# A change to a kernel

A Trainium2 kernel in raw Bass for eight cores. Each change is traced through the code before it is run; then its result is given, and at the end why.

## The inputs

From the reference program:

~~~python
D_MODEL = 1024
BATCH = 1
SEQ = 1024
DEPTH = 1
CHUNK = 64
PLE_DIM = 256
EPS = 1e-6
A_HEADS = 8
A_HEAD_DIM = 64
A_WIDTH = A_HEADS * A_HEAD_DIM
A_LOOKBACK = 8
A_BAND = A_LOOKBACK + 1
REL_CLIP = 128
N_REL = 2 * REL_CLIP + 1
B_HEADS = 4
B_KEY_DIM = 128
B_VAL_DIM = 128
B_QK_WIDTH = B_HEADS * B_KEY_DIM
B_V_WIDTH = B_HEADS * B_VAL_DIM
CONV_WIDTH = 4
B_CONV_CH = 2 * B_QK_WIDTH + B_V_WIDTH
D_FF = ((8 * D_MODEL // 3 + 255) // 256) * 256
N_BRANCH = 2
SPLIT_A = 3 * A_WIDTH
SPLIT_CONV = SPLIT_A + B_CONV_CH
SPLIT_Z = SPLIT_CONV + B_V_WIDTH
SPLIT_BETA = SPLIT_Z + B_HEADS
SPLIT_DECAY = SPLIT_BETA + B_HEADS
D_IN = SPLIT_DECAY + N_BRANCH * D_MODEL
kernel_name = "hybrid_chunked_attn_gated_deltanet_block"
_drawn_inputs = setup_inputs
def setup_inputs(seed: int = 0) -> dict:
    key = jax.random.key(seed)
    ks = jax.random.split(key, 24)
    f32 = jnp.float32
    def nrm(k, shape, scale):
        return jax.random.normal(k, shape, f32) * scale
    def gain(k, shape):
        return 1.0 + 0.1 * jax.random.normal(k, shape, f32)
    x = jax.random.normal(ks[0], (BATCH, SEQ, D_MODEL), f32)
    p = jax.random.normal(ks[1], (DEPTH, BATCH, SEQ, PLE_DIM), f32)
    g_mix = gain(ks[2], (DEPTH, D_MODEL))
    w_in = nrm(ks[3], (DEPTH, D_MODEL, D_IN), D_MODEL ** -0.5)
    conv_w = nrm(ks[4], (DEPTH, CONV_WIDTH, B_CONV_CH), CONV_WIDTH ** -0.5)
    a_log = jnp.log(jax.random.uniform(ks[5], (DEPTH, B_HEADS), f32, 1.0, 16.0))
    dt = jnp.exp(jax.random.uniform(ks[6], (DEPTH, B_HEADS), f32,
                                    np.log(1e-3), np.log(1e-1)))
    dt_bias = dt + jnp.log(-jnp.expm1(-dt))
    rel_bias = nrm(ks[7], (DEPTH, A_HEADS, N_REL), 0.1)
    w_onorm = gain(ks[8], (DEPTH, B_VAL_DIM))
    w_branch_a = nrm(ks[9], (DEPTH, A_WIDTH, D_MODEL), A_WIDTH ** -0.5)
    w_branch_b = nrm(ks[10], (DEPTH, B_V_WIDTH, D_MODEL), B_V_WIDTH ** -0.5)
    w_out = nrm(ks[11], (DEPTH, D_MODEL, D_MODEL), D_MODEL ** -0.5)
    g_ffn = gain(ks[12], (DEPTH, D_MODEL))
    w_gate_up = nrm(ks[13], (DEPTH, D_MODEL, 2 * D_FF), D_MODEL ** -0.5)
    w_down = nrm(ks[14], (DEPTH, D_FF, D_MODEL), D_FF ** -0.5)
    g_ple = gain(ks[15], (DEPTH, D_MODEL))
    w_ple_gate = nrm(ks[16], (DEPTH, D_MODEL, D_MODEL), D_MODEL ** -0.5)
    w_ple_proj = nrm(ks[17], (DEPTH, PLE_DIM, D_MODEL), PLE_DIM ** -0.5)
    g_final = gain(ks[18], (D_MODEL,))
    return {"x": x, "p": p, "g_mix": g_mix, "w_in": w_in, "conv_w": conv_w,
            "a_log": a_log, "dt_bias": dt_bias, "rel_bias": rel_bias, "w_onorm": w_onorm,
            "w_branch_a": w_branch_a, "w_branch_b": w_branch_b, "w_out": w_out,
            "g_ffn": g_ffn, "w_gate_up": w_gate_up, "w_down": w_down,
            "g_ple": g_ple, "w_ple_gate": w_ple_gate, "w_ple_proj": w_ple_proj,
            "g_final": g_final}
def setup_inputs(seed=0):
    import zlib
    import numpy as np
    out = dict(_drawn_inputs(seed))
    spreads = {}
    factors = {'rel_bias': 8.0, 'g_ple': 3.601}
    for name, (base, spread) in spreads.items():
        noise = np.random.default_rng([zlib.crc32(name.encode()), seed]).standard_normal(out[name].shape)
        drawn = base * np.exp(spread * noise) if base else spread * noise
        out[name] = __import__('jax').numpy.asarray(drawn.astype(out[name].dtype))
    for name, factor in factors.items():
        out[name] = (out[name] * factor).astype(out[name].dtype)
    return out
~~~

## The kernel

This version passes the check below. Parts that the changes do not touch are left out, as marked.

~~~python
# ... lines 1 to 3 stand in the diff
from contextlib import ExitStack
CORES, P, D = 8, 128, 1024
S = 1024
KT = D // P
HALF = KT // 2
TILES = S // P
OWN = S - P
A_HEADS, A_DIM, LOOKBACK, REL_CLIP, CHUNK = 8, 64, 8, 128, 64
PAIRS = A_HEADS // 2
# ... lines 13 to 16 left out
BANK = 512
B_HEADS, B_DIM, CONV = 4, 128, 4
# ... lines 19 to 21 left out
ROUNDS = TILES // 2
MATS = TILES * B_HEADS
# ... lines 24 to 28 left out
C_IDENT, C_ONES, C_CUM, C_MASK, C_ONORM, C_FOLD = 0, P, 2 * P, 3 * P, 4 * P, 5 * P
# ... lines 30 to 35 left out
N_PARAM = P_G8 + 8 * KT
THIRDS = ((0, OLD), (OLD, OLD + HALFW), (OLD + HALFW, S))
class Job:
    def __init__(self, kind, pieces, tokens=None, feature=None):
        self.kind, self.pieces, self.tokens, self.feature = kind, pieces, tokens, feature
# ... lines 41 to 66 left out
JOBS, N_EARLY = early_jobs()
Z_JOB = next(j for j, job in enumerate(JOBS) if job.kind == "z")
FIRST_MID = JOBS[Z_JOB].pieces[0][0]
# ... lines 70 to 96 left out
LATE, LATE_ORDER, N_BLOCKS = late_jobs(N_EARLY)
FIRST_LATE = LATE[("out", 0)].pieces[0][0]
N_WIDE = FIRST_MID
JOB_MARK, BLOCK_MARK, MARKED = {}, {}, set()
# ... lines 101 to 107 stand in the diff
    return LATE[name] if isinstance(name, tuple) else JOBS[name]
_last_use = {job_of(name).pieces[i][0]: (name, i) for name, i in _order}
# ... lines 110 to 119 left out
EARLY_RAW, WIDE_RAW, EARLY_W, MID_W, LATE_W = 2, 1 + TILES, 3, 4, 5
OLD_W = EARLY_W + MID_W + LATE_W
# ... lines 122 to 128 stand in the diff
for _n in range(N_WIDE + len(ONCE_AT), N_BLOCKS):
    RAW_SLOT.append(RAW + MORE_AT.index(_n) if _n in MORE_AT else _in_turn.pop(0))
    _in_turn.append(RAW_SLOT[_n])
def raw_slot(n):
    return RAW_SLOT[n]
# ... lines 134 to 149 left out
    last = before(w_slot, n)[0]
# ... lines 151 to 158 left out
RAW_BEFORE = [before(raw_slot, n) for n in range(N_BLOCKS)]
# ... lines 160 to 171 left out
def steps_of_pieces():
    steps = []
# ... lines 174 to 181 stand in the diff
            steps.append([(j, i) for i in range(KT)])
    gates = [(j, i) for j in range(Z_JOB + 1, len(JOBS)) for i in range(KT)]
# ... lines 184 to 189 left out
PIECES = steps_of_pieces()
ATTENTION0 = len(PIECES) - ATTENTION_SLOTS
ENDED = [[j for j, i in pieces if i == KT - 1] for pieces in PIECES]
# ... lines 193 to 203 left out
EMPTIED_BY_ACT = [job.kind in ("value", "z", "gate") for job in JOBS]
EMPTIED = [sum(1 for m in range(j + 1) if EMPTIED_BY_ACT[m] == EMPTIED_BY_ACT[j]) for j in range(len(JOBS))]
def end_of(j):
    return next((n for n, js in enumerate(ENDED) if j in js), -1)
# ... lines 208 to 212 left out
LEVELS0 = 37
RECURSION0 = LEVELS0 + 3
def stages():
    at = {}
    def put(step, name, n=0):
# ... lines 218 to 228 left out
    for h, step in enumerate(HEAD_STEPS):
# ... lines 230 to 240 left out
        step = TAPS_AT.get(f, end_of(j) + 1)
# ... lines 242 to 249 left out
    for step, count in SOLVES_AT.items():
# ... lines 251 to 269 left out
    last = c0 + 3 * (TILES - 1)
# ... lines 271 to 273 left out
    for n, step in enumerate((c0 + 10, c0 + 16, last + 3, ATTENTION0 - 1)):
# ... lines 275 to 298 left out
def raw_order():
    def freed(n):
# ... lines 301 to 307 stand in the diff
    return sorted(range(EARLY_RAW, first), key=lambda n: (freed(n), n)) + list(range(first, N_BLOCKS))
RAW_ORDER = raw_order()
def hybrid_block(nc, x_t, x_own, p_t, blocks, consts_d, params_d, gains_d, bias_d, out_d, gc_rows):
# ... lines 311 to 313 left out
    with ctx:
        BASE, K = 16512, 1024
        PAD = CONV - 1
        def at(name, shape, dt, offset):
            return nc.alloc_sbuf_tensor_at(name, shape, dt, offset=BASE + int(offset) + (64 if offset >= 104 * K else 0))
# ... lines 319 to 336 left out
        gcb = [at(f"gcb{n}", [P, TILES, P], f32, (114 + 4 * n) * K) for n in range(2)]
# ... lines 338 to 344 stand in the diff
        Tc = at("Tc", [P, MATS, SUB], f32, 114 * K)
        TTc = at("TTc", [P, MATS, SUB], f32, 203 * K)
# ... lines 347 to 352 left out
        R, w_, state, kept = four("R", 96), four("w_", 98), four("state", 22), four("kept", 102)
# ... lines 354 to 380 left out
        def tiny(name, n):
            off[0] += (n * 4 + 31) // 32 * 32
            return at(name, [P, n], f32, off[0] - (n * 4 + 31) // 32 * 32)
        params = tiny("params", N_PARAM)
        gates8 = tiny("gates8", TILES * 8)
        (sp_a, sp_b, beta, g_log, neg_gc, gam, ngam, kds, g_end, gdiff, gc_sb, lb, c_b, c_w, c_k, ss, ln_ss, rk, rinv
         ) = (tiny(n, MATS) for n in
              "sp_a sp_b beta g_log neg_gc gam ngam kds g_end gdiff gc_sb lb c_b c_w c_k ss ln_ss rk rinv".split())
        rate, ssq, ln_q, rq, gam_q, sso, ln_o, ro = (tiny(n, 4) for n in "rate ssq ln_q rq gam_q sso ln_o ro".split())
        nmax, row_sum, r_sum = tiny("nmax", 2), tiny("row_sum", 4), tiny("r_sum", 2)
        rstd_tok, neg_own = tiny("rstd_tok", 40), tiny("neg_own", 8)
        ssx, ss_eps, ln_x, rstd_x = tiny("ssx", 8), tiny("ss_eps", 4), tiny("ln_x", 4), tiny("rstd_x", 4)
# ... lines 393 to 399 stand in the diff
        def w_part(n, a):
            s = w_slot(n)
            if s < EARLY_W:
                return w_early[s][a][:, :]
            if s < EARLY_W + MID_W:
                s -= EARLY_W
                return h_new[:, a, 2 * s:2 * s + 2, 0:BANK]
            if s == OLD_W:
                return w_old[a][:, :]
            return w_late[s - EARLY_W - MID_W][a][:, :]
# ... lines 410 to 412 left out
        def raw_block(n):
            r = raw[raw_slot(n)][:, :]
            return r.rearrange("p (k n) -> p k n", k=2) if EARLY_W <= w_slot(n) < EARLY_W + MID_W else r
        ident = consts[:, C_IDENT:C_IDENT + P]
# ... lines 417 to 426 left out
        pair_b = ctx.enter_context(nc.psum_tensor("pair_b", [P, 2 * BANK], f32))
        acc = [acc2[:, n * BANK:(n + 1) * BANK] for n in range(2)]
        one = [one2[:, n * BANK:(n + 1) * BANK] for n in range(2)]
# ... lines 430 to 434 left out
        tok_ps, kk_ps = by_head(one2[:, :]), by_head(pair_b[:, :])
        turn_ps, state_ps = by_head(one[0]), by_head(one[1])
# ... lines 437 to 439 left out
        n64_ps = u64_ps = blocks_of(pair_b[:, 0:BANK], 64)
        def sem(name):
            return ctx.enter_context(nc.semaphore(name))
        def sems(names):
            return [sem(n) for n in names.split()]
# ... lines 445 to 451 stand in the diff
        bias_loaded = [sem(f"bias_loaded{n}") for n in range(A_HEADS // 2)]
        gc_stored = sem("gc_stored")
        hi_made, lo_made, multiplied, emptied_dve, emptied_act = sems(
            "hi_made lo_made multiplied emptied_dve emptied_act")
        h_hi_made, h_lo_made, sq_act, sq_added, sum_ready, rstd_made, rows_made, cols_ready, cols_read = sems(
            "h_hi_made h_lo_made sq_act sq_added sum_ready rstd_made rows_made cols_ready cols_read")
        wg_zeroed, wg_hi, wg_made, g8_ready = sems("wg_zeroed wg_hi wg_made g8_ready")
        rate_made, decay_in, decay_ln, g_made, gc_ready, gc_read, gct_ready, gct_made, gc_done, gdiff_made = sems(
            "rate_made decay_in decay_ln g_made gc_ready gc_read gct_ready gct_made gc_done gdiff_made")
        tap_made, conv_made, silu_made = sems("tap_made conv_made silu_made")
        tok_ready, kk_ready, squares_made, ss_made, r_made, cb_made, dec_made, kdec_made, aT_made, diag_made, ck_made = sems(
            "tok_ready kk_ready squares_made ss_made r_made cb_made dec_made kdec_made aT_made diag_made ck_made")
        tt_made, inv_made, spread_made, spread_pool, t64_made, n32_ready, ns32_made, u32_ready, t32_made, n64_ready, ns64_made, u64_ready, tt_final = sems(
            "tt_made inv_made spread_made spread_pool t64_made n32_ready ns32_made u32_ready t32_made n64_ready ns64_made u64_ready tt_final")
        v_ready, vtok_made, ks_ready, R_made, tr_ready, w_made, ds_ready, kept_made, state_made = sems(
            "v_ready vtok_made ks_ready R_made tr_ready w_made ds_ready kept_made state_made")
        kq_ready, q_made, pT_made, qs_ready, oq_made, gamq_made, o_made, o_inv_made, o_normed, yb_made = sems(
            "kq_ready q_made pT_made qs_ready oq_made gamq_made o_made o_inv_made o_normed yb_made")
        even_ready, sc_ready, sc_read, max_made, pr_made, prT_ready, prT_made, oa_ready, ya_made = sems(
            "even_ready sc_ready sc_read max_made pr_made prT_ready prT_made oa_ready ya_made")
        yT_ready, yT_hi, yT_lo, merged_made, mT_ready, mT_hi, mT_lo = sems(
            "yT_ready yT_hi yT_lo merged_made mT_ready mT_hi mT_lo")
        x_made, x_sq, xg_made, hT_ready, hT_hi, hT_lo, rstdx_made = sems(
            "x_made x_sq xg_made hT_ready hT_hi hT_lo rstdx_made")
        sil_made, hid_made, hidT_ready, hidT_hi, hidT_lo, p_hi, p_lo, sig_made, out_act, out_dve, merge_read, gate_made, z_made, quarter_ready = sems(
            "sil_made hid_made hidT_ready hidT_hi hidT_lo p_hi p_lo sig_made out_act out_dve merge_read gate_made z_made quarter_ready")
# ... lines 478 to 484 stand in the diff
        def make_lo(dve, n):
            dve.wait_ge(hi_made, n + 1)
            nc.vector.tensor_tensor(w_part(n, 1), raw_block(n), w_part(n, 0).bitcast(f32), ALU.subtract).then_inc(lo_made, 1)
        class Ahead:
            def __init__(self, make):
                self.make, self.next = make, 0
            def to(self, last):
                while self.next <= min(last, N_BLOCKS - 1):
                    self.make(self.next)
                    self.next += 1
# ... lines 495 to 498 left out
        def emptied(eng, j):
            eng.wait_ge(emptied_act if EMPTIED_BY_ACT[j] else emptied_dve, EMPTIED[j])
# ... lines 501 to 508 left out
        def half_of(c):
            return slice(c * BANK, (c + 1) * BANK)
        def col(a, t, h):
            return a[:, t * B_HEADS + h:t * B_HEADS + h + 1]
        def cols(a, t):
            return a[:, t * B_HEADS:(t + 1) * B_HEADS].unsqueeze(2).to_broadcast([P, B_HEADS, P])
        def of_head(a, h):
            return a[:, :].rearrange("p (t h) -> p h t", h=B_HEADS)[:, h, :]
# ... lines 517 to 522 left out
        def moved(buf, s):
            return buf[:, PAD - s:PAD - s + S].rearrange("p (t i) -> p t i", i=P)
        LOWER, UPPER = slice(0, 64), slice(64, P)
        block = ctx.enter_context(nc.Block())
        @block.sync
        def _(sp):
            sp.dma_start(params[:, :], params_d).then_inc(params_loaded, 16)
            sp.dma_start(raw[0][:, :], blocks[0]).then_inc(raw_loaded[0], 16)
            for k in range(KT):
                sp.dma_start(x_sb[:, k, :], x_t[k]).then_inc(x_loaded[k], 16)
            sp.dma_start(raw[1][:, :], blocks[1]).then_inc(raw_loaded[1], 16)
            sp.dma_start(consts[:, :], consts_d).then_inc(consts_loaded, 16)
            for n in RAW_ORDER:
                last = RAW_BEFORE[n][0]
                if n in MORE_AT:
                    s = MORE_AT.index(n)
                    if s == 5:
                        sp.wait_ge(yT_ready, 2)
# ... lines 541 to 547 stand in the diff
                        sp.wait_ge(spread_made, 1)
                        sp.wait_ge(spread_pool, ROUNDS - 1)
                    elif t == 0:
                        sp.wait_ge(tr_ready, 1)
                    else:
                        sp.wait_ge(R_made, t)
                    if t == TILES - 1:
                        sp.wait_ge(kq_ready, 1)
                else:
                    lo_wait(sp, last)
                sp.dma_start(raw[raw_slot(n)][:, :], blocks[n]).then_inc(raw_loaded[raw_slot(n)], 16)
            for c, made in ((0, out_act), (1, out_dve)):
                sp.wait_ge(made, 1)
                sp.dma_start(out_d[:, half_of(c)], out_sb[:, half_of(c)]).then_inc(out_stored, 16)
            sp.wait_ge(out_stored, 32)
        @block.gpsimd
        def _(pool):
            g = nc.gpsimd
            masks = consts_d[:, C_MASK:C_MASK + P].unsqueeze(1).to_broadcast([P, TILES, P])
            def load_mask(h):
                pool.dma_start(gcb[h % 2][:, :, :], masks).then_inc(mask_loaded[h % 2], 16)
            def add_gc(h):
                src = gc_rows.rearrange("(t h) i -> h t i", h=B_HEADS)[h].unsqueeze(0).to_broadcast([P, TILES, P])
                pool.wait_ge(mask_loaded[h % 2], 16 * (h // 2 + 1))
                pool.dma_start(gcb[h % 2][:, :, :], src, accum_op=ALU.add).then_inc(gcb_loaded[h % 2], 16)
            for step in range(ATTENTION0):
                for name, n in STAGES[step]:
                    if name == "gc":
                        pool.wait_ge(rstd_made, 1)
                        load_mask(0)
# ... lines 578 to 609 left out
        def _(act):
# ... lines 611 to 618 left out
            ahead = Ahead(lambda n: make_hi(act, n))
            def square_sums(src, scratch, sums):
                for h in range(B_HEADS):
                    A(scratch[:, h, :], src[:, h, :], ACT.Square, accum_out=sums[:, h:h + 1])
                act.drain()
            log_exp()
            act.wait_ge(params_loaded, 16)
            A(rate[:, :], params[:, P_ALOG:P_ALOG + B_HEADS], ACT.Exp).then_inc(rate_made, 1)
            act.wait_ge(wg_zeroed, 1)
            A(wg[:, :, 0:8], params[:, P_G8:].rearrange("p (k c) -> p k c", c=8), ACT.Copy).then_inc(wg_hi, 1)
            def square(k):
                A(sq[k][:, :], x_sb[:, k, :], ACT.Square).then_inc(sq_act, 1)
            ahead.to(0)
            for k in range(KT):
                act.wait_ge(x_loaded[k], 16)
                gain = params[:, P_GMIX + k:P_GMIX + k + 1]
                A(h_old[0][:, k, :], x_sb[:, k, 0:OLD], ACT.Copy, scale=gain).then_inc(h_hi_made, 1)
                A(h_new[:, 0, k, :], x_sb[:, k, OLD:S], ACT.Copy, scale=gain).then_inc(h_hi_made, 1)
                if k not in SQUARES_BY_DVE:
# ... lines 638 to 642 left out
            A(rstd[:, :], rstd[:, :], ACT.Exp, scale=-0.5).then_inc(rstd_made, 1)
            def silu(f):
                act.wait_ge(conv_made, CONV_FEATURES.index(f) + 1)
# ... lines 646 to 648 left out
            def empty(j):
                job_done(act, j)
                c = JOBS[j].feature
                if JOBS[j].kind == "value":
                    A(va_tok[:, c, :], bank_of(j), ACT.Copy, scale=rstd_tok[:, 8 * c:8 * c + 1]).then_inc(emptied_act, 1)
                elif c == 0:
                    log_exp()
                    A(z_sb[:, :], bank_of(j), ACT.Copy, scale=rstd_tok[:, 32:33])
                    A(z_unit[:, :], bank_of(j), ACT.Exp, scale=neg_own[:, 0:1]).then_inc(emptied_act, 1)
                else:
                    A(gate_sb[:, half_of(c - 1)], bank_of(j), ACT.Copy, scale=rstd_tok[:, 32:33]
                      ).then_inc(emptied_act, 1)
            def ended_before(step):
                if step:
                    return ENDED[step - 1]
# ... lines 664 to 670 stand in the diff
                        emptied(act, CONV_JOBS[LAST_THIRD[n] - 1])
                        A(kvb[:, 0:5, n, :], moved(convin[n % 2], 0)[:, 0:5, :], ACT.Copy, scale=tap(n, CONV - 1)
# ... lines 673 to 686 left out
                        A(lb[:, :], sp_a[:, :], ACT.Ln, bias=1.0)
                        A(sp_b[:, :], sp_b[:, :], ACT.Ln, bias=1.0).then_inc(decay_ln, 1)
                    if name == "cum":
                        log_exp()
                        act.wait_ge(gc_ready, 1)
                        A(gc_sb[:, :], one[1][:, 0:MATS], ACT.Copy).then_inc(gc_read, 1)
                        A(neg_gc[:, :], one[1][:, 0:MATS], ACT.Copy, scale=-1.0)
                        A(gam[:, :], one[1][:, 0:MATS], ACT.Exp).then_inc(gc_read, 1)
                        A(g_end[:, :], one[1][:, MATS:2 * MATS], ACT.Exp).then_inc(gc_read, 1)
                    if name == "gc":
                        act.wait_ge(gct_ready, 1)
                        A(gc_t[:, :], pair_b[0:MATS, 0:P], ACT.Copy).then_inc(gct_made, 1)
                        act.wait_ge(gct_made, 1)
                        act.dma_start(gc_rows, gc_t[:, :]).then_inc(gc_stored, 16)
# ... lines 701 to 703 left out
                    if name == "tok":
                        act.wait_ge(tok_ready, n + 1)
                        A(squared[:, :, :], tok_ps, ACT.Square).then_inc(squares_made, 1)
                    if name == "norm":
# ... lines 708 to 712 left out
                        A(of_head(rinv, n), of_head(ln_ss, n), ACT.Exp, scale=0.5).then_inc(r_made, 1)
                    if name == "prep":
                        log_exp()
                        act.wait_ge(gcb_loaded[n % 2], 16 * (n // 2 + 1))
# ... lines 717 to 727 left out
                    if name == "diag" and n == B_HEADS - 1:
                        act.wait_ge(aT_made, B_HEADS)
                        for q in range(4):
                            last = A(Lc[quarter(q), n::B_HEADS, :], aT_all[quarter(q), n::B_HEADS, quarter(q)], ACT.Copy)
# ... lines 732 to 738 stand in the diff
                        A(Ns32[quarter(1), :, :], n32_ps[0][quarter(1), :, :], ACT.Copy)
                        A(Ns32[quarter(3), :, :], n32_ps[1][quarter(3), :, :], ACT.Copy).then_inc(ns32_made, 1)
# ... lines 741 to 746 left out
                    if name == "n64":
                        act.wait_ge(n64_ready, n + 1)
                        A(Ns64[UPPER, :, :], n64_ps[UPPER, :, :], ACT.Copy).then_inc(ns64_made, 1)
                    if name == "u64":
                        act.wait_ge(u64_ready, n + 1)
                        A(aT_all[LOWER, mats(n), UPPER], u64_ps[LOWER, :, :], ACT.Copy).then_inc(tt_final, 1)
# ... lines 753 to 757 left out
                    if name == "tr" and 1 <= n < TILES - 1:
                        act.wait_ge(state_made, n)
                        for h in range(B_HEADS):
                            last = A(kept[:, h, :], state[:, h, :], ACT.Copy, scale=col(g_end, n, h))
                        last.then_inc(kept_made, 1)
# ... lines 763 to 769 stand in the diff
                        A(rq[:, :], ln_q[:, :], ACT.Exp, scale=-0.5).then_inc(q_made, 1)
                    if name == "qs":
# ... lines 772 to 775 left out
                        last.then_inc(oq_made, 1)
                    if name == "bias":
# ... lines 778 to 783 stand in the diff
                        act.wait_ge(o_made, 1)
                        log_exp()
                        square_sums(o_sb, oq, sso)
# ... lines 787 to 798 stand in the diff
                if u < A_HEADS:
# ... lines 800 to 804 left out
                if u == A_HEADS - 1:
                    act.wait_ge(yT_ready, 1)
                    A(yT[1][0][:, :, :], by_head(pair_a[:, half_of(1)]), ACT.Copy).then_inc(yT_hi, 1)
                if 1 <= u <= A_HEADS:
# ... lines 809 to 811 left out
                    A(prT[1 - u % 2][:, :], pair_b[:, 0:WINDOW], ACT.Copy).then_inc(prT_made, 1)
                if u == 2:
                    A(z_unit[:, :], z_unit[:, :], ACT.Ln, bias=1.0)
                    act.drain()
                    A(z_unit[:, :], z_unit[:, :], ACT.Exp, scale=-1.0).then_inc(z_made, 1)
# ... lines 817 to 919 left out
            A(rstd_x[:, 2:3], ln_x[:, 2:3], ACT.Exp, scale=-0.5).then_inc(rstdx_made, 1)
            act.drain()
            act.wait_ge(xg_made, 5)
            A(out_sb[:, half_of(0)], xg[:, half_of(0)], ACT.Copy, scale=rstd_x[:, 2:3]).then_inc(out_act, 1)
        @block.vector
        def _(dve):
            V = nc.vector
            TTs, STT, TS = V.tensor_tensor, V.scalar_tensor_tensor, V.tensor_scalar
            ahead = Ahead(lambda n: make_lo(dve, n))
            V.memset(wg[:, :, :].bitcast(f32), 0.0).then_inc(wg_zeroed, 1)
            V.memset(first_ones[:, :], 1.0)
            dve.wait_ge(params_loaded, 16)
# ... lines 932 to 934 left out
            def add_squares(n):
                a, b, by_act = SQUARE_SUMS[n]
                dve.drain()
                dve.wait_ge(sq_act, by_act)
                TTs(sq[a][:, :], sq[a][:, :], sq[b][:, :], ALU.add).then_inc(sq_added, 1)
            ahead.to(0)
            for k in range(KT):
                gain = params[:, P_GMIX + k:P_GMIX + k + 1]
                dve.wait_ge(h_hi_made, 2 * k + 1)
                STT(h_old[1][:, k, :], x_sb[:, k, 0:OLD], gain, h_old[0][:, k, :].bitcast(f32), ALU.mult, ALU.subtract
                    ).then_inc(h_lo_made, 1)
# ... lines 946 to 969 left out
            def empty(j):
                job, f = JOBS[j], JOBS[j].feature
                job_done(dve, j)
                src, norm = bank_of(j)[:, :job.width], rstd[:, job.tokens[0]:job.tokens[1]]
                if job.kind == "conv":
                    buf = convin[f % 2]
                    TTs(buf[:, PAD + job.tokens[0]:PAD + job.tokens[1]], src, norm, ALU.mult).then_inc(emptied_dve, 1)
                elif job.kind == "key":
                    TTs(ka[:, f, window(job.tokens)], src, norm, ALU.mult).then_inc(emptied_dve, 1)
                else:
                    more = bank_of(j)[:, job.width:2 * job.width]
                    if job.kind == "conv_q":
                        f -= FEATS
                        dst = cq[:, :]
                        dve.drain()
                    else:
                        dst = qa[:, f, :]
                    V.tensor_copy(dst, more)
                    dve.drain()
                    TTs(dst, src, dst, ALU.add).then_inc(emptied_dve, 1)
                    if job.kind == "query":
                        dve.drain()
                        TTs(dst, dst, norm, ALU.mult)
# ... lines 993 to 1005 left out
            def biased(h):
                dve.wait_ge(sc_ready, h // 2 + 1)
                dve.wait_ge(bias_loaded[h // 2], 16)
                if h >= 2:
                    dve.wait_ge(pr_made, h - 1)
                STT(sc[h % 2][:, :], four_banks[:, SCORES_AT[h % 2]:SCORES_AT[h % 2] + WINDOW], A_DIM ** -0.5, bias[:, h, :], ALU.mult, ALU.add
                    ).then_inc(sc_read, 1)
                dve.drain()
                V.tensor_reduce(nmax[:, h % 2:h % 2 + 1], sc[h % 2][:, :], AX.X, ALU.max, negate=True).then_inc(max_made, 1)
# ... lines 1015 to 1017 left out
            for step in range(ATTENTION0):
                if step < RECURSION0:
                    ahead.to(weights_by(step - 1))
                for name, n in STAGES[step]:
# ... lines 1022 to 1045 left out
                    if name == "ends":
                        dve.wait_ge(gc_read, 3)
                        TTs(gdiff[:, :], one[1][:, MATS:2 * MATS], gc_sb[:, :], ALU.subtract).then_inc(gdiff_made, 1)
# ... lines 1049 to 1051 left out
                    if name == "ss":
                        dve.wait_ge(squares_made, n + 1)
                        V.tensor_reduce(of_head(ss, n), squared[:, :, :], AX.X, ALU.add).then_inc(ss_made, 1)
                    if name == "kdec":
                        dve.wait_ge(gc_done, 1)
                        dve.wait_ge(r_made, n + 1)
                        TTs(of_head(c_b, n), of_head(lb, n), of_head(ln_ss, n), ALU.subtract).then_inc(cb_made, 1)
                        TTs(of_head(c_w, n), of_head(beta, n), of_head(rk, n), ALU.mult)
                        last = TTs(of_head(c_k, n), of_head(kds, n), of_head(rk, n), ALU.mult)
                        if n == B_HEADS - 1:
# ... lines 1062 to 1068 stand in the diff
                        dve.wait_ge(kk_ready, n + 1)
                        TTs(aT_all[:, n::B_HEADS, :], kk_ps, gcb[n % 2][:, :, :], ALU.mult).then_inc(aT_made, 1)
# ... lines 1071 to 1107 left out
                    if name == "pq":
# ... lines 1109 to 1115 left out
                        TTs(gam_q[:, :], gam[:, (TILES - 1) * B_HEADS:], rq[:, :], ALU.mult).then_inc(gamq_made, 1)
# ... lines 1117 to 1121 left out
                    if name == "onorm":
                        dve.wait_ge(o_inv_made, 1)
                        for h in range(B_HEADS):
                            last = STT(o_sb[:, h, :], o_sb[:, h, :], ro[:, h:h + 1], onorm, ALU.mult, ALU.mult)
# ... lines 1126 to 1131 stand in the diff
                ahead.to(weights_by(step - 1))
                for j in ENDED[step]:
                    if not EMPTIED_BY_ACT[j]:
                        empty(j)
            def gated_b(c):
                job_done(dve, ("branch_b", c))
# ... lines 1138 to 1144 stand in the diff
                if u >= 2:
                    v = u - 2
# ... lines 1147 to 1238 left out
            TTs(xg[:, half_of(0)], x_res[:, half_of(0)], gains[2][:, half_of(0)], ALU.mult).then_inc(xg_made, 1)
            for q in range(2):
# ... lines 1241 to 1243 left out
                TTs(xg[:, cols_of], x_res[:, cols_of], gains[2][:, cols_of], ALU.mult).then_inc(xg_made, 1)
# ... lines 1245 to 1248 left out
        def _(pe):
            mm, tr = nc.tensor.matmul, nc.tensor.transpose
# ... lines 1251 to 1254 left out
            FIRST_LO = PASSES[1:]
            def piece(j, i, passes=PASSES):
                job = JOBS[j]
                n, part, k = job.pieces[i]
                first, end = i == 0, i == len(job.pieces) - 1
                if first or job.pieces[i - 1][0] != n:
                    lo_wait(pe, n)
                if first and ON_BANK_BEFORE[j] is not None:
                    emptied(pe, ON_BANK_BEFORE[j])
                if first and j == VALUE_JOBS[1]:
                    pe.wait_ge(kdec_made, B_HEADS)
# ... lines 1266 to 1285 left out
            def gates(k, a):
                first, end = k + a == 0, k == KT - 1 and a == 1
                mm(one2[:, 0:OLD], wg[:, k, :], h_old[a][:, k, :], start=first, stop=False)
                mm(one2[:, OLD:BANK], wg[:, k, :], h_new[:, a, k, 0:BANK - OLD], start=False, stop=end)
                return mm(one2[:, BANK:S], wg[:, k, :], h_new[:, a, k, BANK - OLD:], start=first, stop=end)
            for k in range(KT):
                for j in range(FIRST_JOBS):
                    w = w_part(0, 0)[:, k * P:(k + 1) * P]
                    if k == 0:
                        pe.wait_ge(hi_made, 1)
                    pe.wait_ge(h_hi_made, 2 * k + (1 if j == 0 else 2))
                    h = h_old[0][:, k, :] if j == 0 else h_new[:, 0, k, window(JOBS[j].tokens)]
                    mm(bank_of(j)[:, :JOBS[j].width], w, h, start=(k == 0), stop=False)
# ... lines 1299 to 1311 left out
            def heads(out, left, right, ready):
                for h in range(B_HEADS):
                    last = mm(out[:, h, :], left(h), right(h), start=True, stop=True)
                last.then_inc(ready, 1)
# ... lines 1316 to 1335 left out
            for step in range(ATTENTION0):
                for place, (name, n) in enumerate(STAGES[step]):
                    if name == "cols":
                        pe.wait_ge(consts_loaded, 16)
# ... lines 1340 to 1345 left out
                    if name == "cum":
                        pe.wait_ge(g_made, 1)
                        mm(one[1][:, 0:MATS], cum, g_log[:, :], start=True, stop=True)
                        mm(one[1][:, MATS:2 * MATS], ones, g_log[:, :], start=True, stop=True).then_inc(gc_ready, 1)
                    if name == "gc":
                        pe.wait_ge(gc_read, 1)
                        tr(pair_b[0:MATS, 0:P], gc_sb[:, :], ident).then_inc(gct_ready, 1)
                    if name == "tok":
                        pe.wait_ge(silu_made, n + 1)
                        if n:
                            pe.wait_ge(kdec_made, n)
# ... lines 1357 to 1426 left out
                    if name == "tr":
                        pe.wait_ge(tt_final, n // 2 + 1)
# ... lines 1429 to 1431 left out
                        else:
                            pe.wait_ge(vtok_made, 1)
                            emptied(pe, VALUE_JOBS[-1])
                            heads(state_ps, lambda h: aT_all[:, h, :], lambda h: kvb[:, 0, h, :], tr_ready)
# ... lines 1436 to 1442 stand in the diff
                    if name == "kq":
                        pe.wait_ge(silu_made, len(CONV_FEATURES))
                        pe.wait_ge(tt_final, ROUNDS)
# ... lines 1446 to 1457 left out
            def stream(name, x, out, start=0, end=None, begins=True, ends=True):
                pieces = LATE[name].pieces
# ... lines 1460 to 1563 left out
            pieces = LATE[("ple", 1)].pieces
# ... lines 1565 to 1600 left out
def kernel(**inputs):
# ... lines 1602 to 1623 left out
    blocks = np.concatenate([x.reshape(-1, P, 2 * BANK) for x in parts]).astype(f, copy=False)
# ... lines 1625 to 1627 left out
    params = np.zeros((P, N_PARAM), f)
# ... lines 1629 to 1657 left out
    aps.append(nc.dram_tensor("gc_rows", (TILES * B_HEADS, P), mybir.dt.float32, kind="Internal").ap())
# ... lines 1659 to 1661 left out
~~~

## The check

Each version is built for the chip and then run in the instruction-level simulator with its race detector on. The run must end, and the outputs must be finite and agree with the reference within bounds. A version can fail by a data race, a semaphore race, a deadlock, NaN or inf, wrong values, a read of memory that it has not written, or a refusal by the build. The simulator fills memory that was never written with NaN and refuses most reads of bytes that still belong to an earlier tile. The race detector takes semaphore waits and drains, with what follows from them, as order. Queue order serves between TensorE's matmuls and transposes, except in the row-tile case below; on another engine it does not order a compute instruction's write after an earlier compute instruction's read, whatever the distance. It also counts as data races, when nothing orders them, two engines on one PSUM bank and 32-partition quadrant, reads included; two matmuls from different row tiles of one tiling mode into one bank and quadrant; and two Pool instructions in which different Q7 cores both read or both write the same 16 partitions, the cores being counted from each operand's start partition. A wait on an engine's compute instruction covers its earlier compute instructions. Most reads of SBUF or PSUM bytes last written under another tensor's name are refused, padding included.

## Change 1, to the kernel above

~~~diff
--- before.py
+++ after.py
@@ -1,3 +1,4 @@
+import itertools
 import numpy as np
 import concourse.bass as bass
 from concourse import mybir
@@ -101,7 +102,8 @@
 _count = 0
 VALUE_JOBS = [j for j, job in enumerate(JOBS) if job.kind == "value"]
 _order = [(j, i) for j in range(VALUE_JOBS[0]) for i in range(KT)]
-_order += [(j, i) for i in range(KT) for j in VALUE_JOBS]
+VALUE_ORDER = [(j, i) for i in range(KT - 2) for j in VALUE_JOBS] + [(j, i) for j in VALUE_JOBS for i in (KT - 2, KT - 1)]
+_order += VALUE_ORDER
 _order += [(j, i) for j in range(VALUE_JOBS[-1] + 1, len(JOBS)) for i in range(KT)]
 _order += [(name, i) for name, start, end in LATE_ORDER for i in range(start, end)]
 def job_of(name):
@@ -122,7 +124,8 @@
 FIRST_OLD = 2 * B_HEADS
 RAW = EARLY_RAW + WIDE_RAW
 MORE_AT = tuple(FIRST_LATE + n for n in (4,5,6,9,10,16))
-ONCE_AT = (N_WIDE, N_WIDE + 1)
+ONCE_AT = tuple(range(N_WIDE, N_WIDE + 6))
+IN_LEVELS = 3
 ONCE = RAW + len(MORE_AT)
 RAW_SLOT = [n % EARLY_RAW for n in range(N_WIDE)] + [ONCE + s for s in range(len(ONCE_AT))]
 _in_turn = [(EARLY_RAW + s) % RAW for s in range(RAW)]
@@ -174,8 +177,8 @@
     for j in range(FIRST_JOBS, Z_JOB + 1):
         if JOBS[j].kind == "value":
             if j == VALUE_JOBS[0]:
-                for i in range(KT):
-                    steps += [[(v, i) for v in VALUE_JOBS[:2]], [(v, i) for v in VALUE_JOBS[2:]]]
+                ends = list(itertools.accumulate([2, 3] * (KT - 2) + [3, 3, 2, 2]))
+                steps += [VALUE_ORDER[a:b] for a, b in zip([0] + ends, ends)]
         elif JOBS[j].kind in ("key", "z"):
             steps += [[(j, i) for i in range(HALF)], [(j, i) for i in range(HALF, KT)]]
         else:
@@ -301,7 +304,8 @@
         if n < N_WIDE:
             return next(s for s in range(len(PIECES)) if weights_by(s - 1) >= n - EARLY_RAW)
         if n in ONCE_AT:
-            return LEVELS0 + 9
+            i = ONCE_AT.index(n) - IN_LEVELS
+            return LEVELS0 + 9 if i < 0 else RECURSION0 + 3 * (2 * i + 1) + 3
         t = raw_slot(n) - EARLY_RAW - 1
         return LEVELS0 + 8 if t < 0 else RECURSION0 + 3 * t + (0 if t else 2)
     first = N_WIDE + WIDE_RAW + len(ONCE_AT)
@@ -338,7 +342,7 @@
         dec7 = at("dec7", [P, B_HEADS, P], f32, 122 * K)
         squared = at("squared", [P, TILES, P], f32, 124 * K)
         aT_all = at("aT_all", [P, MATS, P], f32, 128 * K)
-        kdec_all = at("kdec_all", [P, B_HEADS, TILES, P], f32, 144 * K)
+        kdec_all = at("kdec_all", [P, TILES, B_HEADS, P], f32, 144 * K)
         Lc = at("Lc", [P, MATS, SUB], f32, 203 * K)
         Y = at("Y", [P, SUB, SUB], f32, 118 * K)
         solved = at("solved", [P, 256], f32, 124 * K)
@@ -393,7 +397,7 @@
         assert off[0] <= 171 * K
         raw = [at(f"raw{s}", [P, 1024], f32, (171 + 4 * s) * K) for s in range(EARLY_RAW)]
         raw += [at(f"raw{EARLY_RAW + s}", [P, 1024], f32, (60 + 4 * s if s else 203) * K) for s in range(WIDE_RAW)]
-        raw += [at(f"raw{RAW + s}", [P, 1024], f32, o * K) for s, o in enumerate((128, 132, 136, 8, 12, 124, 114, 118))]
+        raw += [at(f"raw{RAW + s}", [P, 1024], f32, o * K) for s, o in enumerate((128, 132, 136, 8, 12, 124, 114, 118, 124, 144, 148, 152))]
         w_early = [[at(f"w{s}_{n}", [P, 1024], f32r, (179 + 8 * s + 4 * n) * K) for n in range(2)] for s in range(EARLY_W)]
         w_old = [at(f"wo{n}", [P, 1024], f32r, 4 * n * K) for n in range(2)]
         w_late = [[at(f"wl{s}_{n}", [P, 1024], f32r, (24 + 20 * n + 4 * s) * K) for n in range(2)] for s in range(LATE_W)]
@@ -445,7 +449,8 @@
         params_loaded, consts_loaded, own_loaded, p_loaded, out_stored = sems(
             "params_loaded consts_loaded own_loaded p_loaded out_stored")
         x_loaded = [sem(f"x_loaded{k}") for k in range(KT)]
-        raw_loaded = [sem(f"raw_loaded{s}") for s in range(RAW + len(MORE_AT) + len(ONCE_AT))]
+        raw_loaded = [sem(f"raw_loaded{s}") for s in range(RAW + len(MORE_AT))]
+        raw_loaded += raw_loaded[RAW:RAW + len(ONCE_AT)]
         mask_loaded = [sem(f"mask_loaded{s}") for s in range(2)]
         gain_loaded = [sem(f"gain_loaded{n}") for n in range(3)]
         gcb_loaded = [sem(f"gcb_loaded{s}") for s in range(2)]
@@ -478,7 +483,7 @@
         def lo_wait(eng, n):
             eng.wait_ge(lo_made, n + 1)
         def make_hi(act, n):
-            act.wait_ge(raw_loaded[raw_slot(n)], 16 * (RAW_BEFORE[n][1] + 1))
+            act.wait_ge(raw_loaded[raw_slot(n)], 16 * (RAW_BEFORE[n][1] + (2 if n in MORE_AT else 1)))
             if W_BEFORE[n] is not None:
                 act.wait_ge(multiplied, mark_before(n))
             nc.scalar.activation(w_part(n, 0), raw_block(n), ACT.Copy).then_inc(hi_made, 1)
@@ -541,7 +546,11 @@
                     else:
                         sp.wait_ge(sc_read, (4, 4, 5, A_HEADS, A_HEADS)[s])
                 elif n in ONCE_AT:
-                    sp.wait_ge(tt_final, ROUNDS)
+                    i = ONCE_AT.index(n) - IN_LEVELS
+                    if i < 0:
+                        sp.wait_ge(tt_final, ROUNDS)
+                    else:
+                        sp.wait_ge(ds_ready, 2 * i + 2)
                 elif last is None:
                     t = raw_slot(n) - EARLY_RAW - 1
                     if t < 0:
@@ -664,7 +673,7 @@
                 return range(FIRST_JOBS)
             for step in range(ATTENTION0):
                 for j in ended_before(step):
-                    if j in VALUE_JOBS[:3]:
+                    if j == VALUE_JOBS[3]:
                         empty(j)
                 for name, n in STAGES[step]:
                     if name == "tap":
@@ -732,7 +741,7 @@
                         last.then_inc(diag_made, 1)
                         act.wait_ge(ck_made, 1)
                         for t in range(TILES):
-                            last = A(kdec_all[:, n, t, :], tok_ps[:, t, :], ACT.Copy, scale=col(c_k, t, n))
+                            last = A(kdec_all[:, t, n, :], tok_ps[:, t, :], ACT.Copy, scale=col(c_k, t, n))
                         last.then_inc(kdec_made, 1)
                     if name == "n32":
                         act.wait_ge(n32_ready, n + 1)
@@ -763,7 +772,7 @@
                     if name == "kq":
                         act.wait_ge(kq_ready, 1)
                         log_exp()
-                        lo_wait(act, ONCE_AT[-1])
+                        lo_wait(act, ONCE_AT[1])
                         square_sums(q_ps, oq, ssq)
                         A(ln_q[:, :], ssq[:, :], ACT.Ln, bias=eps_col)
                         act.drain()
@@ -778,6 +787,7 @@
                         act.wait_ge(tr_ready, (3, 5, TILES, TILES)[n])
                         if n == A_HEADS // 2 - 1:
                             act.wait_ge(ds_ready, TILES - 1)
+                            lo_wait(act, ONCE_AT[IN_LEVELS])
                         two = slice(2 * n, 2 * n + 2)
                         act.dma_start(bias[:, two, :], bias_d[:, two, :]).then_inc(bias_loaded[n], 16)
                     if name == "osum":
@@ -787,12 +797,15 @@
                         A(ln_o[:, :], sso[:, :], ACT.Ln, bias=eps_col, scale=1.0 / B_DIM)
                         act.drain()
                         A(ro[:, :], ln_o[:, :], ACT.Exp, scale=-0.5).then_inc(o_inv_made, 1)
+                for j in ENDED[step]:
+                    if j in VALUE_JOBS[:3]:
+                        empty(j)
                 ahead.to(weights_by(step))
                 for j in ended_before(step - 2) if step > 1 else ():
                     if JOBS[j].kind == "conv_q":
                         silu(JOBS[j].feature)
                 for j in ended_before(step):
-                    if EMPTIED_BY_ACT[j] and j not in VALUE_JOBS[:3]:
+                    if EMPTIED_BY_ACT[j] and j not in VALUE_JOBS[:4]:
                         empty(j)
             log_exp()
             for u in range(ATTENTION_SLOTS):
@@ -1062,7 +1075,7 @@
                             last.then_inc(ck_made, 1)
                             continue
                         dve.drain()
-                        TTs(kdec_all[:, n, :, :], tok_ps, of_head(c_k, n).unsqueeze(2).to_broadcast([P, TILES, P]), ALU.mult
+                        TTs(kdec_all[:, :, n, :], tok_ps, of_head(c_k, n).unsqueeze(2).to_broadcast([P, TILES, P]), ALU.mult
                             ).then_inc(kdec_made, 1)
                     if name == "prep":
                         dve.wait_ge(dec_made, n + 1)
@@ -1126,6 +1139,7 @@
                         last.then_inc(o_normed, 1)
                     if name == "score":
                         biased(0)
+                        biased(1)
                 for j in ENDED[step - 1] if step else ():
                     if JOBS[j].kind == "conv_q":
                         finish_query(j)
@@ -1138,7 +1152,7 @@
                 dve.wait_ge(gate_made, c + 1)
                 TTs(prod[c][:, :], acc[c][:, :], gate_sb[:, half_of(2 + c)], ALU.mult).then_inc(merge_read, 1)
             for u in range(ATTENTION_SLOTS):
-                if u + 1 < A_HEADS:
+                if 2 <= u + 1 < A_HEADS:
                     biased(u + 1)
                 if u == ATTENTION_SLOTS - 1:
                     gated_b(0)
@@ -1436,7 +1450,7 @@
                     if name == "ds":
                         pe.wait_ge(w_made, n + 1)
                         if n < TILES - 1:
-                            heads(state_ps, lambda h: kdec_all[:, h, n, :], lambda h: w_[:, h, :], ds_ready)
+                            heads(state_ps, lambda h: kdec_all[:, n, h, :], lambda h: w_[:, h, :], ds_ready)
                         else:
                             pe.wait_ge(pT_made, 1)
                             heads(state_ps, lambda h: pT[:, h, :], lambda h: w_[:, h, :], ds_ready)
~~~

### Trace

1. The diff, hunk by hunk.
- `itertools` is imported.
- `VALUE_ORDER` reorders the value pieces: K pieces 0 to 5 interleave over the jobs, then pieces 6 and 7 run job by job.
- `ONCE_AT` grows from 2 to 6 blocks, with `IN_LEVELS = 3`.
- `steps_of_pieces` cuts `VALUE_ORDER` with `ends`.
- `freed` gets new steps for the once-blocks.
- `kdec_all` becomes [P, TILES, B_HEADS, P]; its two writes and its `ds` read follow.
- `raw` gains buffers at 124, 144, 148 and 152 K.
- `raw_loaded` of the once-slots aliases that of the `MORE_AT` slots, whose wait becomes 32.
- SP waits for `tt_final` or `ds_ready` on once-blocks.
- ACT empties value jobs 0 to 2 at the end of their step, and job 3 at the start of the next.
- `kq` waits for `ONCE_AT[1]`; bias load 3 also waits for `ONCE_AT[3]`.
- `biased(1)` moves from u = 0 into stage `score`.

2. Value cutting. `[:2]` and `[2:]` with cuts 2 and 3 mean five value jobs, v0 to v4, so 40 pieces. `ends` sums 6 × 5 + 3 + 3 + 2 + 2 = 40 over 16 steps, and the old loop also gave 16. The last four steps hold v0.6, v0.7, v1.6; then v1.7, v2.6, v2.7; then v3; then v4. `_order` uses the same list, so the multiplication marks and the execution agree. Each job still meets its K pieces in ascending order, so its start and stop pieces stay first and last.

3. Does `emptied_act` still count in job order? Calling those four steps a, b, c and d: v0 is emptied at the end of a, v1 and v2 at the end of b, v3 at the start of d, and v4 at the end of d+1 through `j not in VALUE_JOBS[:4]`. The order is 0, 1, 2, 3, 4, which `EMPTIED[j]` assumes.

4. Can ACT block by waiting in step b for pieces of step b? Those pieces need hi and lo parts. ACT ran `ahead.to(weights_by(step - 1))` at the end of the previous step. DVE runs the same bound before its own `ENDED[step]` empties, so for DVE's empties to complete the bound must already cover the pieces of that step. The stage work of the step comes earlier in ACT's program. No cycle shows.

5. Slots. RAW = 2 + 9 = 11, `MORE_AT` takes 11 to 16, and once-blocks take 17 to 22. The offsets tuple has 12 entries, so slot 17 is 114 K, 18 is 118 K, 19 is 124 K, and 20 to 22 are 144, 148 and 152 K. Each is 4 KiB.

6. The shared semaphore: can a once-wait of 16 be met by a `MORE_AT` DMA? Once-block s must already be converted on ACT when `MORE_AT` block s is issued. SP waits for `sc_read` 4, 4, 5, 8, 8 there, and for `yT_ready` 2 at s = 5. `sc_read` 4 comes from `biased(3)`, which waits for `pr_made` 2, made by ACT in its attention loop. The once-blocks are the first six mid blocks. With two K pieces each, the eight z pieces take four and the first gate job takes the next two. ACT's preparation of these comes in its earlier loop, so 16 has been consumed before the second DMA. `RAW_BEFORE[n][1]` is 0 for the used-once `MORE_AT` slots, so the 32 = 16 × 2 requires both loads. The Trainium skill page on DMA warns that two DMAs in flight on one semaphore can mix their counts; here they are never in flight together.

7. `kdec_all` bytes. One t holds 4 × 128 × 4 = 2 KiB. Slot 20 covers t = 0, 1; slot 21 t = 2, 3; slot 22 t = 4, 5. SP waits for `ds_ready` 2, 4 and 6, that is, after `ds` 0..1, 0..3 and 0..5. Each `ds` reads only `kdec_all[:, n, h, :]`, and the `heads` increment sits on the last matmul, which completes in order. The writes came before those reads through `kdec_made`. The old head-major layout would have kept every slab alive; the new one closes this. t = 6, at 156 K, is untouched.

8. Layout of the writers: ACT writes `[:, t, n, :]` from `tok_ps[:, t, :]`. DVE writes `[:, :, n, :]`, [P, 8, 128] with step 512, from one PSUM input and one SBUF scalar broadcast. Both are legal, and both agree with the read.

9. Bias overlap. The waits of the loads (`tr_ready` 3, 5, 8, 8) and the refills of 128, 132 and 136 K after `sc_read` 4, 4, 5 fit a bias tile of 5 KiB per pair starting at 128 K. Pair 3 would then be 143 to 148 K and cover slot 20, but not 21. The new `lo_wait(act, ONCE_AT[IN_LEVELS])` covers DVE's read, and DVE's lo waits for the hi. The declaration of `bias` is left out, so this is an inference. That load runs at step ATTENTION0 - 1, when the z block has long been prepared, so the added wait cannot cycle on ACT.

10. Slot 19 at 124 K shares bytes with `squared` and `solved`. `tt_final` 4 follows the solves on every round, and `squared` was used before them. Later users of 124 K, suggested by the `yT_ready` 2 wait of the other 124 K buffer, are in left-out declarations. `ONCE_AT[2]` is the third z block, and PE waits for its lo before the z product, so a consumer chained behind later PE work is ordered. No printed line shows a writer that escapes this. Slots 17 and 18 keep the old guard, as `ONCE_AT[1]` is the old `ONCE_AT[-1]`.

11. SP order and deadlock. `freed` gives 46 for the first three, then 46, 52 and 58. The other wide slots give 45, 42, 43, 46, 49, 52, 55, 58 and 61. Sorting places each load near the step that frees it: `ds_ready` 6 is near 40 + 15 + 3 = 58. Does a gate piece need block N_WIDE + 5 before `ds` 5? Then PE would wait for itself. The placement of gates is in left-out lines 184 to 189. The z blocks themselves cannot arrive before step 46, which puts the second gate block clearly later, but the distance to 58 cannot be formed. This remains a risk, not a finding.

12. `biased(1)`: its needs are `sc_ready` 1 and `bias_loaded[0]`, both already awaited by `biased(0)`. For h = 1 there is no `pr_made` wait. It writes `sc[1]` and `nmax[:, 1:2]`, distinct from h = 0. The attention loop condition `2 <= u + 1` skips it at u = 0, so `sc_read` and `max_made` still count eight. The first wait, for head 0, is met by the same first increment. PSUM reads stay behind `sc_ready`, and PE reuses those banks by `sc_read` counts whose meaning is unchanged.

13. Forecast. The riskiest accesses are the DMAs into 144 to 156 K while the recursion runs; they are closed by `sp.wait_ge(ds_ready, 2 * i + 2)` together with the token-major layout. The shared semaphores are closed by the attention waits. What remains is a deadlock through the late third once-load, or an unseen tenant of 124 or 148 to 156 K. No printed line establishes either, so a pass is expected.

Verdict before the run: it passes the check (chance of passing: 69 in 100).

### Result

The version failed with a data race.

~~~text
RaceCondition: Single-core race (core 0)
READ(raw11_189) without proper synchronization with prior op WRITE(raw11_189) that updates raw_loaded11 to 48, but this READ only waited on raw_loaded11 >= 32. The prior op is SDMA packets on HWDGE queue of SP (qSPDynamicHW) engines 0,1,2,3,4,5,6,7,8,9,10,11,12,13,14,15 (#83 on engine 0).
Prior Instruction I-379 :  SP DMACopy wait:S[lo_made]>=57 out=[dt.float32@raw11_189_set:[[1024, 128], [1, 1024]]] in=[dt.float32@blocks_set+9568256:[[1024, 128], [1, 1024]]] queue=qSPDynamicHW mode=Copy oob_is_err=True cce_op=AluOpType.bypass single_packet=False ant_dge_precooked=True  update:S[raw_loaded11]+=16
Current Instruction I-1281 : ACT Activation wait:S[multiplied]>=90 out=[dt.float32r@w2_0_205_set:[[1024, 128], [1, 1024]]] in=[dt.float32@raw11_189_set:[[1024, 128], [1, 1024]], 0, 1, 0] func=ActivationFunctionType.Copy  update:S[hi_made]++1
~~~

## Trying a fix

The current instruction is ACT's `make_hi`, which waits for `raw_loaded11` at 32. The prior one is SP's DMA that raises it to 48. Its source offset 9568256 is 73 × 131072, so it loads block 73; it waited for `lo_made` 57, which frees slot 11 from block 56. The slot loop appends every `RAW_SLOT[_n]` to `_in_turn`, so the `MORE_AT` slots 11 to 16 are reused. Block 73 is not in `MORE_AT` and gets 16 × (1 + 1) = 32. Change 1 aliased the semaphore with once-slot 17, so the counts are 16, 32 and 48. The added count was tied to `n in MORE_AT`, but it belongs to every block in slots `RAW` to `ONCE - 1`. Testing the slot mends all six and keeps the sharing.

~~~diff
--- before.py
+++ after.py
@@ -484,5 +484,5 @@
             eng.wait_ge(lo_made, n + 1)
         def make_hi(act, n):
-            act.wait_ge(raw_loaded[raw_slot(n)], 16 * (RAW_BEFORE[n][1] + (2 if n in MORE_AT else 1)))
+            act.wait_ge(raw_loaded[raw_slot(n)], 16 * (RAW_BEFORE[n][1] + (2 if RAW <= raw_slot(n) < ONCE else 1)))
             if W_BEFORE[n] is not None:
                 act.wait_ge(multiplied, mark_before(n))
~~~

The first `MORE_AT` block in slot 11 still waits for 32, and block 73 now waits for 48, the value its own load reaches. Once-slots start at `ONCE` and never enter `_in_turn`, so they keep 16. There are six slots on each side of the alias, so each shared semaphore gets just one once-load, and no wait exceeds its total. The message comes late in ACT's program, which speaks for the earlier loads, but a later tenant conflict could still show. Chance of passing: 88 in 100.

The patched version passed the check.

The run confirms that the slot test gives block 73's reader the full count, and that no later fault was hidden behind it; no chip ran the patched version. The patch cures the fault: `make_hi` now waits for the load it reads. It gives up nothing of change 1, since the shared semaphores, the six once-blocks and the new layout of `kdec_all` all stay. No other printed wait on `raw_loaded` needs the same mend.

## Why change 1 failed

A wait on a cumulative DMA semaphore has to count every load that raised it before, whichever buffer that load filled. Before the change each raw slot had its own semaphore, so `16 * (RAW_BEFORE[n][1] + 1)` was the full count for every block. The Trainium skill's DMA page says that data has landed only at the full count, so a chip could convert stale bytes too (not run).

The trace in hindsight. Step 6 went wrong. It asked first whether a once-wait of 16 could be met by a `MORE_AT` load, and then closed the other direction with "`RAW_BEFORE[n][1]` is 0 for the used-once `MORE_AT` slots". That slots 11 to 16 serve one late block each was assumed. The printed loop refutes it: `_in_turn.append(RAW_SLOT[_n])` returns each slot to the queue from which later blocks pop.

Following slot 11 past its first late block would have shown a third load and a reader for which `n in MORE_AT` is false. The step's conclusion that 32 requires both loads is right for block 56 and silent on block 73.

Steps 9 to 11 looked for overlapping bytes and a deadlock; the message concerns neither, and the patched version passed with those lines as they were. Step 13 repeated the error of step 6: "The shared semaphores are closed by the attention waits" is false for block 73, whose load waits for `lo_made` and whose reader waited for too low a count.

To carry over. When two buffers come to share a DMA semaphore, list every load on it through the last reuse of either buffer. Check each reader's threshold against that list, especially where the extra count depends on the block but the sharing depends on the slot.
